# A change to a kernel

A Trainium2 kernel in raw Bass. Each change is traced through the code before it is run; then its result is given, and at the end why.

## The inputs

From the reference program:

~~~python
D_MODEL = 1024
BATCH = 1
SEQ = 256
DEPTH = 1
DEC_BATCH = 8
DEC_SEQ = 8
PAST_LEN = 2048
PAGE_SIZE = 128
MIX_W = D_MODEL
SSM_W = MIX_W // 2
SSM_CH = 16
SSM_GROUPS = SSM_W // SSM_CH
SSM_P = 64
N_HEADS = 8
V_DIM = (MIX_W - SSM_W) // N_HEADS
NOPE_DIM = 64
ROPE_DIM = 32
QK_DIM = NOPE_DIM + ROPE_DIM
Q_RANK = D_MODEL // 4
KV_RANK = D_MODEL // 8
D_IN = SSM_W + Q_RANK + KV_RANK + ROPE_DIM
ROPE_BASE = 10000.0
Q_BLOCK = 128
N_GROUPS = 4
EXPERTS_PER_GROUP = 8
N_EXPERTS = N_GROUPS * EXPERTS_PER_GROUP
TOP_K = 2
D_EXPERT = D_MODEL // 4
EPS = 1e-6
DT_MIN = 0.001
DT_MAX = 0.1
kernel_name = 'hymba_s5_mla_hier_moe_step'
~~~

The reference program's inputs, by name, type and shape:

~~~text
x_prompt: float32 [1, 256, 1024]
x_sample: float32 [8, 8, 1024]
cache_ckv: float32 [1, 160, 128, 128]
cache_krope: float32 [1, 160, 128, 32]
state_ssm_re: float32 [1, 8, 32, 64]
state_ssm_im: float32 [1, 8, 32, 64]
page_table: int32 [8, 16]
norm1_g: float32 [1, 1024]
w_in: float32 [1, 1024, 928]
ssm_a_re: float32 [1, 32, 64]
ssm_a_im: float32 [1, 32, 64]
ssm_log_dt: float32 [1, 32]
ssm_b_re: float32 [1, 32, 64, 16]
ssm_b_im: float32 [1, 32, 64, 16]
ssm_c_re: float32 [1, 32, 16, 64]
ssm_c_im: float32 [1, 32, 16, 64]
ssm_d: float32 [1, 512]
ssm_w_glu: float32 [1, 512, 512]
ssm_b_glu: float32 [1, 512]
q_norm_g: float32 [1, 256]
w_uq: float32 [1, 256, 8, 96]
kv_norm_g: float32 [1, 128]
w_uk: float32 [1, 128, 8, 64]
w_uv: float32 [1, 128, 8, 64]
qk_norm_q: float32 [1, 96]
qk_norm_k: float32 [1, 96]
out_norm_ssm: float32 [1, 512]
out_norm_attn: float32 [1, 512]
w_out: float32 [1, 1024, 1024]
norm2_g: float32 [1, 1024]
w_router_group: float32 [1, 1024, 4]
b_router_group: float32 [1, 4]
w_router_expert: float32 [1, 1024, 32]
b_router_expert: float32 [1, 32]
w_gate: float32 [1, 32, 1024, 256]
w_up: float32 [1, 32, 1024, 256]
w_down: float32 [1, 32, 256, 1024]
~~~

## The kernel

This version passes the check below. Parts that the changes do not touch are left out, as marked.

~~~python
import math
from contextlib import ExitStack
import numpy as np
import concourse.bass as bass
from concourse import mybir
ALU = mybir.AluOpType
ACT = mybir.ActivationFunctionType
AX = mybir.AxisListType.X
F32 = mybir.dt.float32
U32 = mybir.dt.uint32
I32 = mybir.dt.int32
P = 128
D = 1024
SEQ = 256
NB, NQ = 8, 8
NS = NB * NQ
T = SEQ + NS
TT = 3
TP = TT * P
KD = D // P
SSM_W, CH, GROUPS, SP = 512, 16, 32, 64
LT = GROUPS * SP // P
H, VD, NOPE, ROPE = 8, 64, 64, 32
HR = ROPE // 2
QK = NOPE + ROPE
QR, KR = 256, 128
ZW = QR + KR + ROPE
DIN = SSM_W + ZW
# ... lines 29 to 31 left out
NG, EG, NE, FE = 4, 8, 32, 256
# ... lines 33 to 51 left out
def shape_constants():
# ... lines 53 to 57 left out
    col("ident")[:] = np.eye(P)
# ... lines 59 to 78 left out
    col("valid")[:] = col("tok") < T
    col("beyond")[:] = np.where(col("tok") < T, 0.0, FAR)
    col("half")[:, 0] = p // SLOTS
    e = np.arange(8)
    col("early8")[:] = (e[None, :] < e[:, None]).reshape(1, 64)
    col("early4")[:] = (e[None, :4] < e[:4, None]).reshape(1, 16)
    col("even")[:] = (p[:, None] // SP) == ((p[None, :] // CH) % 2)
    col("quad")[:] = (p[:, None] // 32) == np.arange(4)[None, :]
    return c
# ... lines 88 to 94 stand in the diff
    ROW[_n] = (_at, _at + _w)
    _at += _w
NROW = _at
class Chain:
    def __init__(self, eng, sem):
# ... lines 100 to 106 left out
    def link(self, ins):
        self.inc(ins)
        self.sync()
        return ins
def build_program(nc, I, O):
    with ExitStack() as ctx:
# ... lines 113 to 115 left out
        def S(name):
            if name not in sems:
                sems[name] = ctx.enter_context(nc.semaphore(name))
            return sems[name]
# ... lines 120 to 125 left out
        xs_dram = nc.dram_tensor("normed_tokens", [T, D], F32).ap()
        lists_dram = nc.dram_tensor("slot_lists", [ROUNDS * SLOTS * NE, 4], F32).ap()
        y2_dram = nc.dram_tensor("expert_rows", [2 * T, D], F32).ap()
# ... lines 129 to 135 left out
        R = sb("region_ssm_then_ring", 18432)
        O1 = sb("region_projection_then_w_out", 8192)
        cst_early = O1[:, 7392:7392 + NCONST - LASTING]
        ident = C("ident")
        QT = sb("region_qT", 3072)
# ... lines 141 to 143 left out
        LP = sb("region_loop", 2560)
        uT = sb("uT", 4 * T)
# ... lines 146 to 149 left out
        vrow = sb("vector_rows", P)
# ... lines 151 to 153 left out
        ckvT = sb("ckv_new_T", TP)
        g_row = sb("gain_rows", KR + 2 * QK)
        par = sb("ssm_params", 16 * 16)
        small = sb("small", 160)
# ... lines 158 to 166 left out
        w_in = R[:, 0:KD * DIN].rearrange("p (k n) -> p k n", k=KD)
        bre, bim = R[:, 0:5120], R[:, 5120:10240]
# ... lines 169 to 178 left out
        qT = QT[:, 0:H * T].rearrange("p (h t) -> p h t", h=H)
# ... lines 180 to 186 left out
        bdr, bdi = LP[:, 0:512], LP[:, 512:1024]
# ... lines 188 to 203 left out
        def bc(ap, dim, n):
            shape = list(ap.shape)
            shape.insert(dim, n)
            return ap.unsqueeze(dim).to_broadcast(shape)
# ... lines 208 to 230 left out
        def gather_unit(pool, slot, b):
            off = bass.IndirectOffsetOnAxis(ap=page_idx[:, slot:slot + 1], axis=0)
            last = limit(pool, far_row, b)
            pool.indirect_dma_start(out=cache[slot], out_offset=None, in_=cache_rows, in_offset=off,
                                    bounds_check=last, oob_is_err=False).then_inc(S(f"pages{slot}"), 16)
            pool.indirect_dma_start(out=cachr[slot], out_offset=None, in_=rope_rows, in_offset=off,
                                    bounds_check=last, oob_is_err=False).then_inc(S(f"pages{slot}"), 16)
# ... lines 238 to 242 left out
        def pool_seq(pool, b, par, gather):
# ... lines 244 to 248 left out
            pool.tensor_tensor(f_4, bre[:, sl], f_sin, ALU.mult).then_inc(S("rotated"), 1)
# ... lines 250 to 308 left out
        def pe_tail(pe, t, par, part):
            if part == 0:
                wait(pe, "max_ready", t, 1)
                wait(pe, "lat_copied", t, 0)
                pe.transpose(ps[MB][:, 0:P], soft[:, 0:P], ident).then_inc(S("max_T"), 1)
# ... lines 314 to 316 left out
            if part == 2:
# ... lines 318 to 325 left out
                pe.matmul(ps[AB][0:NS, KR:KR + 1], ssum, C("ones")[:, 0:1], start=True, stop=True).then_inc(S("values_done"), 1)
            if part == 3:
                wait(pe, "lat_scaled", t, 1)
                pe.transpose(ps[MB][:, 256:384], olat[:, :], ident).then_inc(S("lat_T"), 1)
        def act_seq_(act, b, par, t):
            def copy_latents(g):
                wait(act, "c_transposed", b, g + 1)
                wait(act, "scored", b, 4 * (g - 1))
                act.activation(cT[g % 2], ps[TB][:, :], ACT.Copy).then_inc(S("c_copied"), 1)
            def square(n):
                wait(act, "keys_made", b, n + 1)
                wait(act, "summed", b, n - 1)
                act.activation(sq[n % 2], ps[n % 2][:, :], ACT.Square, scale=QK ** -0.5).then_inc(S("squared"), 1)
# ... lines 339 to 382 left out
        def act_olat(act, t):
            wait(act, "lat_T", t, 1)
            o = olT.rearrange("p (h b q) -> p h b q", h=H, b=NB)[:, :, bass.ds(t, 1), :]
            act.activation(o, ps[MB][:, 256:256 + NS].rearrange("p (h o q) -> p h o q", h=H, o=1), ACT.Copy).then_inc(S("lat_copied"), 1)
# ... lines 387 to 392 left out
        def ve_tail(ve, t, par, part):
            s64 = Ssb[par][0:NS, 1024:1088]
            if part == 0:
                scale_scores(ve, t, 1, par)
                ve.tensor_tensor(v3(s64, H), v3(s_new[0:NS, bass.ds(t * NS, NS)], H),
                                 bc(C("smask", NS)[:, bass.ds(t * NQ, NQ)], 1, H), ALU.add).then_inc(S("tail_dve"), 1)
# ... lines 399 to 402 left out
            if part == 2:
# ... lines 404 to 406 left out
                ve.tensor_scalar(sdiag, ident[0:NS, 0:NS], m64, None, ALU.mult).then_inc(S("diag_ready"), 1)
            if part == 3:
                wait(ve, "max_row", t, 1)
                s = v3(Ssb[par], 17)
                ve.tensor_tensor(s, s, bc(ps[MB][:, 128:128 + NS], 1, 17), ALU.subtract).then_inc(S("centred"), 1)
# ... lines 412 to 414 left out
            if part == 5:
                wait(ve, "values_done", t, 1)
                ve.reciprocal(rl, ps[AB][0:NS, KR:KR + 1]).then_inc(S("tail_dve"), 1)
                ve.wait_ge(S("tail_dve"), t * 3 + 3)
                wait(ve, "lat_T", t, 0)
                ve.tensor_scalar(olat[0:NS, :], ps[AB][0:NS, 0:KR], rl, None, ALU.mult).then_inc(S("lat_scaled"), 1)
        def ve_seq(ve, b, half, par, t):
# ... lines 422 to 432 left out
            def add_rope(u):
# ... lines 434 to 436 left out
                ve.tensor_tensor(ap, ap, bc(kr2[:, :], 2, H), ALU.add).then_inc(S("sums_ready"), 1)
# ... lines 438 to 485 left out
        def ve_states(ve, b):
            tsl = seq_slices(b)[2]
            wait(ve, "products", b, 1)
            ve.tensor_tensor(bre[:, tsl], f_1, f_3, ALU.subtract)
            ve.tensor_tensor(bim[:, tsl], f_t, f_f, ALU.add).then_inc(S("states"), 1)
# ... lines 491 to 494 left out
        def rounds(eng, seq):
            seq(0, 0, 0, None)
            def two_sequences(i):
                seq(i * 2 + 1, i, 1, i * 2)
                seq(i * 2 + 2, i + 1, 0, i * 2 + 1)
            pairs_from(eng, (NB - 2) // 2, two_sequences)
# ... lines 501 to 506 stand in the diff
            post_pool(pool)
        def pe_loop(pe):
            rounds(pe, lambda b, half, par, t: pe_seq(pe, b, half, par, t))
            post_pe(pe)
# ... lines 511 to 530 left out
        qrs = [ckvT[:, 0:256], g_row[:, 0:256]]
# ... lines 532 to 534 left out
        craw = R[:, 10496:11520].rearrange("p (a m e s) -> p a m e s", a=2, m=4, e=2)
        xst = R[:, 11520:12544].rearrange("p (a i e c) -> p a i e c", a=2, i=LT, e=2)
        junk = R[:, 14080:15104]
        rt = [R[:, 12544 + 384 * i:12544 + 384 * (i + 1)] for i in range(4)]
        qr4 = R[:, 14080:15104].rearrange("p (h e d) -> p h e d", h=H, e=4)
        ldt = small[:, 0:2]
        ms1, ms2, msq, msk = small[:, 2:5], small[:, 5:11], small[:, 16:40], small[:, 40:64]
        msA, msS, msH = small[:, 64:67], small[:, 67:70], small[:, 70:73]
        def prm(k):
            return par[:, 16 * k:16 * k + 16]
        (p_dt, p_mag, p_ang, p_k, p_th, p_f, p_sin, p_cos, p_lr, p_li, p_den, p_cr, p_ci, p_a, p_b,
         p_ab) = [prm(k) for k in range(16)]
        def vcol(name):
# ... lines 548 to 558 stand in the diff
        for name, b in order:
            nth[name] = (b, uses[b])
            uses[b] += 1
        pre_uses = list(uses)
        def fill(eng, name):
            b, n = nth[name]
            if n:
                eng.wait_ge(S(f"free{b}"), n)
            return ps[b]
        def filled(ins, name):
            ins.then_inc(S(f"full{nth[name][0]}"), 1)
        def read(eng, name):
            b, n = nth[name]
            eng.wait_ge(S(f"full{b}"), n + 1)
            return ps[b]
        def was_read(ins, name):
            return ins.then_inc(S(f"free{nth[name][0]}"), 1)
        def used(eng, name):
            b, n = nth[name]
            eng.wait_ge(S(f"free{b}"), n + 1)
# ... lines 579 to 616 left out
        first, second, routed, where, prod = rv(96), rv(96), rv(96), rv(96), rv(96)
# ... lines 618 to 632 left out
        def load_expert(sp, r, e, eh, s):
            sl = bass.ds(e, 1)
            need(sp, "gate_up_done", r * NE + e - 1)
            for a, name in enumerate(("w_gate", "w_up")):
                sp.dma_start(ring[s][:, 2048 * a:2048 * (a + 1)].rearrange("p (h x) -> p h x", h=2),
                             I[name][0][sl].rearrange("e (h p c) f -> (e p) h (c f)", h=2, c=4)).then_inc(S(f"gate_up_loaded{s}"), 16)
            need(sp, "down_done", r * NE + e - 1)
            sp.dma_start(ring[s][:, 4096:6144].rearrange("p (j n) -> p j n", j=2),
                         I["w_down"][0][sl].rearrange("e (j p) n -> (e p) j n", j=2)).then_inc(S(f"down_loaded{s}"), 16)
# ... lines 642 to 648 left out
        def post_sync(sp):
            wait(sp, "scored", NB - 1, 16)
            wait(sp, "summed", NB - 1, 16)
            sp.dma_start(w_glu, I["ssm_w_glu"][0].rearrange("(k p) n -> p k n", p=P)).then_inc(S("w_glu_loaded"), 16)
            wait(sp, "values_done", NB - 1, 1)
            sp.dma_start(g2row, I["norm2_g"].to_broadcast([P, D])).then_inc(S("g2_loaded"), 16)
            with nc.allow_non_contiguous_dma(reason="router weights"):
                used(sp, "y3")
                sp.dma_start(w_r[:, :].rearrange("p (k n) -> p k n", k=KD)[:, :, 0:NG],
                             I["w_router_group"][0].rearrange("(k p) n -> p k n", p=P)).then_inc(S("router_loaded"), 16)
                sp.dma_start(w_r[:, :].rearrange("p (k n) -> p k n", k=KD)[:, :, NG:],
                             I["w_router_expert"][0].rearrange("(k p) n -> p k n", p=P)).then_inc(S("router_loaded"), 16)
                sp.dma_start(b_r[:, 0:NG], I["b_router_group"].to_broadcast([P, NG])).then_inc(S("router_loaded"), 16)
                sp.dma_start(b_r[:, NG:], I["b_router_expert"].to_broadcast([P, NE])).then_inc(S("router_loaded"), 16)
            used(sp, "hf0")
            used(sp, "hf1")
            for a, (pn, sn) in enumerate((("re_p", "re_s"), ("im_p", "im_s"))):
                sp.dma_start(O[pn].rearrange("o (i e) p -> (o i) (e p)", e=2), hstates[0:LT, 256 * a:256 * a + P]).then_inc(S("outputs_stored"), 16)
# ... lines 667 to 693 left out
            for i in range(TT):
                n = P if i < 2 else NS
                for a in range(2):
                    sp.dma_start(R[0:n, 3072 * a + i * D:3072 * a + (i + 1) * D],
                                 y2_dram[a * T + i * P:a * T + i * P + n, :]).then_inc(S(f"rows{i}_back"), 16)
# ... lines 699 to 705 left out
        def post_pool(pool):
            wait(pool, "centred", NB - 1, 1)
            wait(pool, "values_done", NB - 1, 1)
            pool.memset(soT[:, :, T:TP], 0.0).then_inc(S("post_pads"), 1)
            used(pool, "s7")
            pool.memset(sqT[:, :, T:TP], 0.0).then_inc(S("post_pads"), 1)
# ... lines 712 to 734 left out
            def gather(r, e, eh, s):
# ... lines 736 to 738 left out
                last = limit(pool, 2 * T - 1, r * NE + e)
                pool.indirect_dma_start(out=Xg[s], out_offset=None, in_=xs_halves,
                                        in_offset=bass.IndirectOffsetOnAxis(ap=gsi[:, s:s + 1], axis=0),
                                        bounds_check=last, oob_is_err=False).then_inc(S(f"tokens{s}"), 16)
            def scatter(r, e, eh, s):
# ... lines 744 to 748 left out
                last = limit(pool, 4 * T - 1, r * NE + e)
                pool.indirect_dma_start(out=y2_halves, out_offset=bass.IndirectOffsetOnAxis(ap=gsi[:, 2 + s:3 + s], axis=0),
                                        in_=Yo[s], in_offset=None, bounds_check=last, oob_is_err=False).then_inc(S(f"scattered{s}"), 16)
# ... lines 752 to 769 left out
            pool.memset(small[0:1, 150:151], 0.0).then_inc(S("moe_done"), 1)
        def post_pe(pe):
# ... lines 772 to 820 left out
            for h in range(H):
# ... lines 822 to 825 left out
                v0, v1 = v[:, h * VD:(h + 1) * VD], v[:, 512 + h * VD:512 + (h + 1) * VD]
# ... lines 827 to 844 left out
            def out_proj(i, a):
                src, k0, n0 = (soT, 0, 512 * a) if a < 2 else (attT, 4, 512 * (a - 2))
# ... lines 847 to 919 left out
            def h_T(r, e, eh, s):
                pe.wait_ge(S("act_ready"), r * NE + e + 1)
                need(pe, "h_copied", r * NE + e)
                pe.transpose(ps[4][:, 0:P], hS, ident).then_inc(S("h_T"), 1)
# ... lines 924 to 955 left out
        def post_act(act):
            st = chain(act, "act_steps")
            def rsqrt(ap, src, scale):
                st.link(act.activation(ap, src, ACT.Ln, bias=EPS, scale=scale))
                return act.activation(ap, ap, ACT.Exp, scale=-0.5)
            wait(act, "states", NB - 1, 1)
            for a, src in enumerate((bre, bim)):
                last = v3(src, LT)[:, :, SEQ:T].rearrange("p i (b q) -> p b i q", b=NB)[:, :, :, NQ - 1]
                act.activation(v3(hlast[:, a * P:(a + 1) * P], NB), last, ACT.Copy).then_inc(S("last_states"), 1)
# ... lines 965 to 977 left out
            for h in range(H):
# ... lines 979 to 982 left out
                if h == 3:
                    act.wait_ge(S("glu_out"), 1)
                    used(act, "s7")
                    act.activation(sqT[:, :, 0:T], v3(yT, 4), ACT.Square, scale=0.25).then_inc(S("ssm_squared"), 1)
# ... lines 987 to 994 left out
            rsqrt(msA, msA, 1.0).then_inc(S("rs_att_ready"), 1)
# ... lines 996 to 998 left out
            for i in range(TT):
                act.wait_ge(S("h_ready"), i + 1)
                st.link(act.activation(junk_h, x[:, i * D:(i + 1) * D], ACT.Square, scale=1 / 32, accum_out=msH[:, i:i + 1]))
                rsqrt(msH[:, i:i + 1], msH[:, i:i + 1], 1.0).then_inc(S("rs2_ready"), 1)
# ... lines 1003 to 1008 left out
            def x_copy(r, e, s):
                act.wait_ge(S("x_T"), r * NE + e + 1)
                need(act, "gate_up_done", r * NE + e - 1)
                act.activation(XgT[s], ps[s][:, :], ACT.Copy).then_inc(S("x_copied"), 1)
# ... lines 1013 to 1016 left out
            def y_copy(r, e, eh, s):
                act.wait_ge(S("down_done"), r * NE + e + 1)
                need(act, f"scattered{s}", (r * (NE // 2) + eh) * 16)
                act.activation(Yo[s], ps[5 + s][:, :], ACT.Copy).then_inc(S("y_copied"), 1)
# ... lines 1021 to 1038 left out
        def post_ve(ve):
# ... lines 1040 to 1076 left out
            tt(soT[:, :, 0:T], v3(yT, 4), bc(gain4, 2, T), ALU.mult).then_inc(S("so_ready"), 1)
# ... lines 1078 to 1160 left out
            tt(v3(routed, TT), v3(routed, TT), bc(C("valid"), 2, NE), ALU.mult).then_inc(S("routed_ready"), 1)
# ... lines 1162 to 1173 left out
            tt(v3(tgi[:, :], 2), v3(tgt, 2), bc(C("beyond"), 1, 2), ALU.add).then_inc(S("list_rows_ready"), 1)
# ... lines 1175 to 1226 left out
        def _(sp):
            sp.dma_start(x[:, 0:D], I["x_prompt"][0, 0:P, :]).then_inc(S("x0_loaded"), 16)
            sp.dma_start(x[:, D:2 * D], I["x_prompt"][0, P:2 * P, :]).then_inc(S("x1_loaded"), 16)
            sp.dma_start(x[0:NS, 2 * D:3 * D], I["x_sample"].rearrange("b t d -> (b t) d")).then_inc(S("x2_loaded"), 16)
            sp.dma_start(cst[:, :], I["shape_constants"][:, 0:LASTING]).then_inc(S("constants_loaded"), 16)
            sp.dma_start(cst_early, I["shape_constants"][:, LASTING:]).then_inc(S("constants_loaded"), 16)
            with nc.allow_non_contiguous_dma(reason="small tables"):
                sp.dma_start(ldt[0:LT, :], I["ssm_log_dt"].rearrange("o (i e) -> (o i) e", e=2)).then_inc(S("log_dt_loaded"), 16)
                sp.dma_start(pgt[0:UP, :], I["page_table"].rearrange("b (h g) -> g (b h)", g=UP)).then_inc(S("pages_loaded"), 16)
# ... lines 1236 to 1241 stand in the diff
            for a, name in enumerate(("state_ssm_re", "state_ssm_im")):
                sp.dma_start(sraw[:, a * P:(a + 1) * P],
# ... lines 1244 to 1250 stand in the diff
                for a, name in enumerate(("ssm_c_re", "ssm_c_im")):
                    for e in range(2):
                        sp.dma_start(craw[:, a, :, e, :],
                                     I[name].rearrange("o (m g) c p -> (o g c) m p", m=4)).then_inc(S("c_loaded"), 16)
            sp.dma_start(g_row[:, 0:KR], I["kv_norm_g"].to_broadcast([P, KR])).then_inc(S("gains_loaded"), 16)
            sp.dma_start(g_row[:, KR:KR + QK], I["qk_norm_q"].to_broadcast([P, QK])).then_inc(S("gains_loaded"), 16)
            sp.dma_start(g_row[:, KR + QK:], I["qk_norm_k"].to_broadcast([P, QK])).then_inc(S("gains_loaded"), 16)
            sp.dma_start(w_uq[:, :, :], I["w_uq"][0].rearrange("(k p) h d -> p k (h d)", p=P)).then_inc(S("w_uq_loaded"), 16)
            sp.dma_start(w_uk[:, :], I["w_uk"][0].rearrange("r h d -> r (h d)")).then_inc(S("w_kv_loaded"), 16)
            sp.dma_start(w_uv[:, :], I["w_uv"][0].rearrange("r h d -> r (h d)")).then_inc(S("w_kv_loaded"), 16)
            sp.dma_start(lists_dram, I["empty_lists"]).then_inc(S("lists_emptied"), 16)
            sp.wait_ge(S("latents_ready"), 2)
            for i in range(2):
                sp.dma_start(O["ckv_p"][0, i], ckvn[:, i * KR:(i + 1) * KR]).then_inc(S("outputs_stored"), 16)
                sp.dma_start(O["kr_p"][0, i], krn[:, i * ROPE:(i + 1) * ROPE]).then_inc(S("outputs_stored"), 16)
            sp.dma_start(O["ckv_s"].rearrange("o b t r -> (o b t) r"), ckvn[0:NS, 2 * KR:]).then_inc(S("outputs_stored"), 16)
# ... lines 1267 to 1270 left out
            sp.dma_start(w_out, I["w_out"][0].rearrange("(k p) n -> p k n", p=P)).then_inc(S("w_out_loaded"), 16)
            post_sync(sp)
        @block.gpsimd
        def _(pool):
# ... lines 1275 to 1284 left out
            pool.memset(vrow[NS:P, :], 0.0).then_inc(S("pads_set"), 1)
            pool.wait_ge(S("pads_set"), 6)
            pool.wait_ge(S("page_rows_ready"), 1)
            for u in range(4):
                gather_unit(pool, u, 0)
            pool_loop(pool)
# ... lines 1291 to 1297 stand in the diff
            pe.transpose(b[:, 128:256], sraw[:, 0:P], ident)
            filled(pe.transpose(b[:, 256:384], sraw[:, P:2 * P], ident), "vec")
            for i in range(TT):
                pe.wait_ge(S("xn_ready"), i + 1)
                for g in range(2):
                    b = fill(pe, f"xT{2 * i + g}")
                    for k in range(4):
                        c = i * D + (4 * g + k) * P
                        ins = pe.transpose(b[:, k * P:(k + 1) * P], xn[:, c:c + P], ident)
                    filled(ins, f"xT{2 * i + g}")
# ... lines 1308 to 1336 stand in the diff
                for m in range(4):
# ... lines 1338 to 1343 stand in the diff
                for i in range(TT):
                    ins = pe.transpose(b[:, i * P:(i + 1) * P], cqn[:, i, k * P:(k + 1) * P], ident)
                filled(ins, f"cq{k}")
            pe.wait_ge(S("latents_ready"), 2)
            b = fill(pe, "ckvT")
# ... lines 1349 to 1354 stand in the diff
            for i in range(TT):
                for g, (lo, hi) in enumerate(((0, 512), (512, 768))):
                    b = fill(pe, f"q{i}{g}")
                    for k in range(2):
                        ins = pe.matmul(b[:, 0:hi - lo], cqT[:, k, i * P:(i + 1) * P], w_uq[:, k, lo:hi],
                                        start=(k == 0), stop=(k == 1))
                    filled(ins, f"q{i}{g}")
            pe.wait_ge(S("w_kv_loaded"), 32)
            used(pe, "ckvT")
            for i in range(TT):
                b = fill(pe, f"k{i}")
                filled(pe.matmul(b[:, :], ckvT[:, i * P:(i + 1) * P], w_uk[:, :], start=True, stop=True), f"k{i}")
# ... lines 1367 to 1382 stand in the diff
                    b = fill(pe, f"{what}{h}")
                    for i in range(TT):
                        ins = pe.transpose(b[0:QK, i * P:(i + 1) * P], src[:, i, h, :], ident)
                    filled(ins, f"{what}{h}")
            for g in range(2):
                b = fill(pe, f"uk{g}")
                for h in range(4):
                    c = (4 * g + h) * NOPE
                    ins = pe.transpose(b[0:NOPE, h * P:(h + 1) * P], w_uk[:, c:c + NOPE], ident)
                filled(ins, f"uk{g}")
            b = fill(pe, "qr")
            pe.wait_ge(S("q_rope_spread"), 1)
            for h in range(H):
                ins = pe.transpose(b[:, h * NS:(h + 1) * NS], qr4[0:NS, h].rearrange("p e d -> p (e d)"), ident[0:NS, 0:NS])
            filled(ins, "qr")
            used(pe, "uk1")
            used(pe, "uk0")
            for h in range(H):
                used(pe, f"qT{h}")
                used(pe, f"kT{h}")
            b = fill(pe, "qa")
            for h in range(H):
                ins = pe.matmul(b[:, h * NS:(h + 1) * NS], w_ukT[0:NOPE, h, :], qT[0:NOPE, h, SEQ:T], start=True, stop=True)
            filled(ins, "qa")
            b = fill(pe, "sn")
            for h in range(H):
                ins = pe.matmul(b[0:NS, h * NS:(h + 1) * NS], kT[0:QK, h, SEQ:T], qT[0:QK, h, SEQ:T], start=True, stop=True)
            filled(ins, "sn")
# ... lines 1411 to 1414 left out
        def _(act):
            st = chain(act, "act_steps")
            def rsqrt(ap, scale=1.0):
                st.link(act.activation(ap, ap, ACT.Ln, bias=EPS, scale=scale))
                return act.activation(ap, ap, ACT.Exp, scale=-0.5)
# ... lines 1420 to 1423 left out
            rsqrt(ms1).then_inc(S("rs1_ready"), 1)
            used(act, "vec")
            act.activation(p_dt, vcol("log_dt"), ACT.Exp).then_inc(S("pole_exps_ready"), 1)
# ... lines 1427 to 1431 left out
            for m in range(4):
                b = read(act, f"u{m}")
                was_read(act.activation(uT[:, m * T:(m + 1) * T], b[:, 0:T], ACT.Copy), f"u{m}")
            for i in range(TT):
                b = read(act, f"z{i}")
                was_read(act.activation(z[:, i, :], b[:, 0:ZW], ACT.Copy), f"z{i}")
                used(act, f"z{i}")
                st.inc(act.activation(junk[:, 0:QR], z[:, i, 0:QR], ACT.Square, scale=1 / 16, accum_out=ms2[:, i:i + 1]))
                st.inc(act.activation(junk[:, QR:QR + KR], z[:, i, QR:QR + KR], ACT.Square, scale=KR ** -0.5,
# ... lines 1441 to 1446 stand in the diff
                    o = O1[:, i * 768 + lo:i * 768 + hi]
                    was_read(act.activation(o, b[:, 0:hi - lo], ACT.Copy), f"q{i}{g}")
            for i in range(TT):
                b = read(act, f"k{i}")
                was_read(act.activation(kk[:, i, :, 0:NOPE], v3(b[:, :], H), ACT.Copy), f"k{i}")
            for i in range(2):
                b = read(act, f"v{i}")
                was_read(act.activation(v[:, i * 512:(i + 1) * 512], b[:, :], ACT.Copy), f"v{i}")
            act.wait_ge(S("q_rotated"), 1)
            act.activation(QT[:, 0:2304], O1[:, 0:2304], ACT.Square, scale=QK ** -0.5).then_inc(S("qk_squared"), 1)
            act.wait_ge(S("k_filled"), 1)
# ... lines 1458 to 1471 stand in the diff
            act_loop(act)
        @block.vector
        def _(ve):
            st = chain(ve, "dve_steps")
            ve.wait_ge(S("log_dt_loaded"), 16)
            ve.tensor_copy(v3(vrow[0:LT, :], 2), bc(ldt[0:LT, :], 2, SP)).then_inc(S("log_dt_spread"), 1)
# ... lines 1478 to 1483 left out
            b = read(ve, "vec")
            st.inc(ve.tensor_copy(st0[:, :], b[:, 128:384]))
            was_read(ve.tensor_copy(vec[:, :], b[:, 0:NROW]), "vec")
            used(ve, "vec")
            for i in range(6):
                b = read(ve, f"xT{i}")
                k0, t0 = 4 * (i % 2), (i // 2) * P
                was_read(ve.tensor_tensor(nT[:, k0:k0 + 4, t0:t0 + P], v3(b[:, :], 4),
                                          bc(vcol("norm1_g")[:, k0:k0 + 4], 2, P), ALU.mult), f"xT{i}")
            b = read(ve, "page")
            was_read(ve.tensor_scalar(page_all[:, :], b[:, 0:16], float(PAGE // RUN), C("pgrow"), ALU.mult, ALU.add), "page")
            used(ve, "page")
            ve.tensor_copy(page_idx[:, :], page_all[:, 0:4]).then_inc(S("page_rows_ready"), 1)
            ar, ai = vcol("ssm_a_re"), vcol("ssm_a_im")
# ... lines 1498 to 1530 left out
            t = [v3(rt[i][:, 0:256], LT) for i in range(4)]
            crb, cib = bc(p_cr, 2, CH), bc(p_ci, 2, CH)
            st.inc(ve.tensor_tensor(t[0], crb, braw[:, 0], ALU.mult))
            st.inc(ve.tensor_tensor(t[1], cib, braw[:, 1], ALU.mult))
            st.inc(ve.tensor_tensor(t[2], crb, braw[:, 1], ALU.mult))
            st.inc(ve.tensor_tensor(t[3], cib, braw[:, 0], ALU.mult))
            st.sync()
            for e in range(2):
# ... lines 1539 to 1544 stand in the diff
            b = read(ve, "ct0")
            was_read(ve.tensor_tensor(v3(CT[:, 0:512], 4), v3(b[:, :], 4), bc(C("even"), 1, 4), ALU.mult), "ct0")
# ... lines 1547 to 1552 stand in the diff
                ve.tensor_scalar(cqn[:, i, :], z[:, i, 0:QR], ms2[:, i:i + 1], None, ALU.mult).then_inc(S("cq_ready"), 1)
            for i in range(TT):
                ins = ve.scalar_tensor_tensor(out=ckvn[:, i * KR:(i + 1) * KR], in0=z[:, i, QR:QR + KR],
                                              scalar=ms2[:, 3 + i:4 + i], in1=g_row[:, 0:KR], op0=ALU.mult, op1=ALU.mult)
                if i < 2:
# ... lines 1558 to 1565 left out
                st.sync()
                st.inc(ve.tensor_tensor(out1, t[0], t[1], ALU.subtract))
                ve.tensor_tensor(out2, t[2], t[3], ALU.add).then_inc(sem, 1)
            kr3 = v3(krn[:, :], TT)
            zr = z[:, :, QR + KR:ZW]
# ... lines 1571 to 1586 stand in the diff
            t = [r.rearrange("p (i h d) -> p i h d", i=TT, h=H) for r in rt]
            rotate(q[:, :, :, NOPE:NOPE + HR], q[:, :, :, NOPE + HR:], bc(cos3, 2, H), bc(sin3, 2, H), t,
                   q[:, :, :, NOPE:NOPE + HR], q[:, :, :, NOPE + HR:], S("q_rotated"))
            ve.tensor_copy(kk[:, :, :, NOPE:], bc(kr3, 2, H)).then_inc(S("k_filled"), 1)
            ve.wait_ge(S("qk_squared"), 1)
            ve.tensor_reduce(msq, v3(QT[:, 0:2304], 24), AX, ALU.add).then_inc(S("qk_sums_ready"), 1)
            ve.wait_ge(S("qk_squared"), 2)
# ... lines 1594 to 1608 stand in the diff
            for name, dst, rows in (("qr", qrp, P), ("qa", qa, P), ("sn", s_new, NS)):
                b = read(ve, name)
                o = dst[0:rows, :].rearrange("p (b h t) -> p h b t", b=NB, h=H)
                was_read(ve.tensor_copy(o, b[0:rows, :].rearrange("p (h b t) -> p h b t", h=H, b=NB)), name)
            ve_loop(ve)
_INS = ["x_prompt", "x_sample", "cache_ckv", "cache_krope", "state_ssm_re", "state_ssm_im", "page_table", "norm1_g",
        "w_in", "ssm_a_re", "ssm_a_im", "ssm_log_dt", "ssm_b_re", "ssm_b_im", "ssm_c_re", "ssm_c_im", "ssm_d",
        "ssm_w_glu", "ssm_b_glu", "q_norm_g", "w_uq", "kv_norm_g", "w_uk", "w_uv", "qk_norm_q", "qk_norm_k",
        "out_norm_ssm", "out_norm_attn", "w_out", "norm2_g", "w_router_group", "b_router_group", "w_router_expert",
        "b_router_expert", "w_gate", "w_up", "w_down"]
_OUTS = [("y_p", (1, SEQ, D)), ("y_s", (NB, NQ, D)), ("ckv_p", (1, 1, SEQ // PAGE, PAGE, KR)),
         ("kr_p", (1, 1, SEQ // PAGE, PAGE, ROPE)), ("re_p", (1, 1, GROUPS, SP)), ("im_p", (1, 1, GROUPS, SP)),
         ("ckv_s", (1, NB, NQ, KR)), ("kr_s", (1, NB, NQ, ROPE)), ("re_s", (1, NB, GROUPS, SP)), ("im_s", (1, NB, GROUPS, SP))]
# ... lines 1622 to 1628 left out
def kernel(**inputs):
# ... lines 1630 to 1634 left out
    arrays, I, O = {}, {}, {}
    for name in _INS:
        a = _np.ascontiguousarray(inputs[name])
        arrays[f"in_{name}"] = a
        I[name] = nc.dram_tensor(f"in_{name}", a.shape, _mybir.dt.from_np(a.dtype), kind="ExternalInput").ap()
    a = shape_constants()
    arrays["in_shape_constants"] = a
    I["shape_constants"] = nc.dram_tensor("in_shape_constants", a.shape, _mybir.dt.from_np(a.dtype), kind="ExternalInput").ap()
    a = empty_lists()
    arrays["in_empty_lists"] = a
    I["empty_lists"] = nc.dram_tensor("in_empty_lists", a.shape, _mybir.dt.from_np(a.dtype), kind="ExternalInput").ap()
    for name, shape in _OUTS:
        O[name] = nc.dram_tensor(f"out_{name}", shape, F32, kind="ExternalOutput").ap()
# ... lines 1648 to 1650 left out
~~~

## The check

Each version is built for the chip and then run in the instruction-level simulator with its race detector on. The run must end, and the outputs must be finite and agree with the reference within bounds. A version can fail by a data race, a semaphore race, a deadlock, NaN or inf, wrong values, a read of memory that it has not written, or a refusal by the build. The simulator fills memory that was never written with NaN and refuses most reads of bytes that still belong to an earlier tile.

## Change 1, to the kernel above

~~~diff
--- before.py
+++ after.py
@@ -88,7 +88,8 @@
 def empty_lists():
     return np.full((ROUNDS * SLOTS * NE, 4), FAR, np.float32)
 _ROWS = [("log_dt", 16), ("norm1_g", 8), ("ssm_d", 4), ("ssm_b_glu", 4), ("q_norm_g", 2), ("out_norm_ssm", 4),
-         ("out_norm_attn", 4), ("ssm_a_re", 16), ("ssm_a_im", 16)]
+         ("out_norm_attn", 4), ("ssm_a_re", 16), ("ssm_a_im", 16),
+         ("qk_norm_q", 1), ("qk_norm_k", 1)]
 ROW = {}
 _at = 0
 for _n, _w in _ROWS:
@@ -501,6 +502,7 @@
             seq(NB - 1, NB // 2 - 1, 1, NB - 2)
         def pool_loop(pool):
             pool.wait_ge(S("pole_exps_ready"), 2)
+            used(pool, "bu30")
             used(pool, "bu31")
             used(pool, "qr")
             rounds(pool, lambda b, half, par, t: pool_seq(pool, b, par, t is not None and not (isinstance(b, int) and b == NB - 1)))
@@ -548,11 +550,15 @@
             a, b = ROW[name]
             return vec[:, a:b]
         order = [("vec", 6), ("xT0", 0), ("xT1", 1), ("xT2", 2), ("xT3", 3), ("xT4", 4), ("xT5", 5),
-                 ("page", 7), ("ct0", 6), ("u0", 0), ("u1", 1), ("u2", 2), ("u3", 3),
-                 ("z0", 4), ("z1", 5), ("z2", 7), ("ct1", 6), ("bd0", 0), ("bd1", 1), ("cq0", 2), ("cq1", 3),
-                 ("ckvT", 4), ("q00", 5), ("q01", 6), ("q10", 7), ("q11", 0), ("q20", 1), ("q21", 2),
-                 ("k0", 3), ("k1", 4), ("k2", 5), ("v0", 6), ("v1", 7)]
-        order += [(f"bu{i}", i % 8) for i in range(2 * LT)]
+                 ("page", 7), ("u0", 0), ("u1", 1), ("u2", 2), ("u3", 3), ("ct0", 6), ("ct1", 7),
+                 ("z0", 4), ("z1", 5), ("z2", 0), ("bd0", 1), ("bd1", 2)]
+        def bu_groups(m):
+            return [f"bu{2 * (4 * m + j) + a}" for a in range(2) for j in range(4)]
+        order += [(name, n) for n, name in enumerate(bu_groups(0))]
+        order += [("cq0", 2), ("cq1", 3), ("ckvT", 4)]
+        order += [(name, n) for m in range(1, 4) for n, name in enumerate(bu_groups(m))]
+        order += [("q00", 5), ("q01", 6), ("q10", 7), ("q11", 0), ("q20", 1), ("q21", 2),
+                  ("k0", 3), ("k1", 4), ("k2", 5), ("v0", 6), ("v1", 7)]
         order += [(f"qT{h}", h) for h in range(8)] + [(f"kT{h}", h) for h in range(8)]
         order += [("uk0", 0), ("uk1", 1), ("qr", 2), ("qa", 3), ("sn", 4)]
         nth, uses = {}, [0] * 8
@@ -1236,6 +1242,10 @@
             for name in ("norm1_g", "ssm_d", "ssm_b_glu", "q_norm_g", "out_norm_ssm", "out_norm_attn"):
                 a, b = ROW[name]
                 sp.dma_start(vrow[a:b, :], I[name].rearrange("o (r p) -> (o r) p", p=P)).then_inc(S("rows_loaded"), 16)
+            for name in ("qk_norm_q", "qk_norm_k"):
+                a, b = ROW[name]
+                sp.dma_start(vrow[a:b, 0:QK], I[name]).then_inc(S("rows_loaded"), 16)
+                sp.dma_start(vrow[a:b, QK:P], I[name][:, 0:P - QK]).then_inc(S("rows_loaded"), 16)
             for name in ("ssm_a_re", "ssm_a_im"):
                 a, b = ROW[name]
                 sp.dma_start(vrow[a:b, :], I[name].rearrange("o (i e) p -> (o i) (e p)", e=2)).then_inc(S("rows_loaded"), 16)
@@ -1244,7 +1254,7 @@
                              I[name].rearrange("o b (i e) p -> (o b i) (e p)", e=2)).then_inc(S("rows_loaded"), 16)
             for k0 in (0, 4):
                 sp.dma_start(w_in[:, k0:k0 + 4, :],
-                             I["w_in"][0, k0 * P:(k0 + 4) * P, :].rearrange("(k p) n -> p k n", p=P)).then_inc(S("w_in_loaded"), 16)
+                             I["w_in"][0, k0 * P:(k0 + 4) * P, :].rearrange("(k p) n -> p k n", p=P)).then_inc(S(f"w_in_loaded{k0 // 4}"), 16)
             with nc.allow_non_contiguous_dma(reason="64-byte rows of the input matrices"):
                 for a, name in enumerate(("ssm_b_re", "ssm_b_im")):
                     sp.dma_start(braw[:, a], I[name].rearrange("o (i e) p c -> (o e p) i c", e=2)).then_inc(S("b_loaded"), 16)
@@ -1291,7 +1301,7 @@
         @block.tensor
         def _(pe):
             pe.wait_ge(S("constants_loaded"), 32)
-            pe.wait_ge(S("rows_loaded"), 16 * 10)
+            pe.wait_ge(S("rows_loaded"), 16 * 14)
             pe.wait_ge(S("log_dt_spread"), 1)
             b = fill(pe, "vec")
             pe.transpose(b[:, 0:NROW], vrow[0:NROW, :], ident[0:NROW, 0:NROW])
@@ -1308,29 +1318,28 @@
             pe.wait_ge(S("page_table_ready"), 1)
             b = fill(pe, "page")
             filled(pe.matmul(b[:, 0:16], C("pgsel", UP), pgf[0:UP, 0:16], start=True, stop=True), "page")
-            pe.wait_ge(S("c_loaded"), 64)
-            def c_transposes(a):
-                b = fill(pe, f"ct{a}")
-                for m in range(4):
-                    ins = pe.transpose(b[:, m * P:(m + 1) * P], craw[:, a, m].rearrange("p e s -> p (e s)"), ident)
-                filled(ins, f"ct{a}")
-            c_transposes(0)
-            pe.wait_ge(S("w_in_loaded"), 32)
             for i in range(6):
                 used(pe, f"xT{i}")
             for m in range(4):
                 b = fill(pe, f"u{m}")
                 for k in range(KD):
+                    if m == 0 and k % 4 == 0:
+                        pe.wait_ge(S(f"w_in_loaded{k // 4}"), 16)
                     ins = pe.matmul(b[:, 0:T], w_in[:, k, m * P:(m + 1) * P], nT[:, k, 0:T],
                                     start=(k == 0), stop=(k == KD - 1))
                 filled(ins, f"u{m}")
+            pe.wait_ge(S("c_loaded"), 64)
+            for a in range(2):
+                b = fill(pe, f"ct{a}")
+                for m in range(4):
+                    ins = pe.transpose(b[:, m * P:(m + 1) * P], craw[:, a, m].rearrange("p e s -> p (e s)"), ident)
+                filled(ins, f"ct{a}")
             for i in range(TT):
                 b = fill(pe, f"z{i}")
                 for k in range(KD):
                     ins = pe.matmul(b[:, 0:ZW], nT[:, k, i * P:(i + 1) * P], w_in[:, k, SSM_W:DIN],
                                     start=(k == 0), stop=(k == KD - 1))
                 filled(ins, f"z{i}")
-            c_transposes(1)
             pe.wait_ge(S("b_spread"), 4)
             for a in range(2):
                 b = fill(pe, f"bd{a}")
@@ -1338,6 +1347,16 @@
                     ins = pe.transpose(b[:, m * P:(m + 1) * P],
                                        xst[:, a, 4 * m:4 * m + 4].rearrange("p i e c -> p (i e c)"), ident)
                 filled(ins, f"bd{a}")
+            used(pe, "bd0")
+            used(pe, "bd1")
+            used(pe, "u3")
+            def input_products(m):
+                for n, name in enumerate(bu_groups(m)):
+                    bd, j = (bdr, bdi)[n // 4], 32 * (n % 4)
+                    b = fill(pe, name)
+                    filled(pe.matmul(b[:, 0:T], bd[j:j + 32, m * P:(m + 1) * P], uT[j:j + 32, m * T:(m + 1) * T],
+                                     start=True, stop=True), name)
+            input_products(0)
             pe.wait_ge(S("cq_ready"), 3)
             for k in range(2):
                 b = fill(pe, f"cq{k}")
@@ -1349,6 +1368,8 @@
             for i in range(TT):
                 ins = pe.transpose(b[:, i * P:(i + 1) * P], ckvn[:, i * KR:(i + 1) * KR], ident)
             filled(ins, "ckvT")
+            for m in range(1, 4):
+                input_products(m)
             used(pe, "cq0")
             used(pe, "cq1")
             pe.wait_ge(S("w_uq_loaded"), 16)
@@ -1367,16 +1388,6 @@
             for i in range(2):
                 b = fill(pe, f"v{i}")
                 filled(pe.matmul(b[:, :], ckvT[:, i * P:(i + 1) * P], w_uv[:, :], start=True, stop=True), f"v{i}")
-            used(pe, "bd0")
-            used(pe, "bd1")
-            used(pe, "u3")
-            for i in range(LT):
-                m, j = i // 4, 32 * (i % 4)
-                for a, bd in enumerate((bdr, bdi)):
-                    name = f"bu{2 * i + a}"
-                    b = fill(pe, name)
-                    filled(pe.matmul(b[:, 0:T], bd[j:j + 32, m * P:(m + 1) * P], uT[j:j + 32, m * T:(m + 1) * T],
-                                     start=True, stop=True), name)
             for what, src, ready in (("qT", q, "q_ready"), ("kT", kk, "k_ready")):
                 pe.wait_ge(S(ready), 1)
                 for h in range(H):
@@ -1441,6 +1452,9 @@
                                       accum_out=ms2[:, 3 + i:4 + i]))
                 st.sync()
             rsqrt(ms2).then_inc(S("rs_latent_ready"), 1)
+            for i in range(LT):
+                b = read(act, f"bu{2 * i}")
+                was_read(act.activation(bre[:, i * T:(i + 1) * T], b[:, 0:T], ACT.Copy), f"bu{2 * i}")
             for i in range(TT):
                 for g, (lo, hi) in enumerate(((0, 512), (512, 768))):
                     b = read(act, f"q{i}{g}")
@@ -1458,14 +1472,8 @@
             for i in range(TT):
                 used(act, f"k{i}")
             act.activation(KT[:, 0:2304], O1[:, 2304:4608], ACT.Square, scale=QK ** -0.5).then_inc(S("qk_squared"), 1)
-            act.wait_ge(S("qk_sums_ready"), 1)
-            rsqrt(msq).then_inc(S("rs_qk_ready"), 1)
             act.wait_ge(S("qk_sums_ready"), 2)
-            rsqrt(msk).then_inc(S("rs_qk_ready"), 1)
-            for i in range(LT):
-                for a, dst in enumerate((bre, bim)):
-                    b = read(act, f"bu{2 * i + a}")
-                    was_read(act.activation(dst[:, i * T:(i + 1) * T], b[:, 0:T], ACT.Copy), f"bu{2 * i + a}")
+            rsqrt(small[:, 16:64]).then_inc(S("rs_qk_ready"), 1)
             for h in range(H):
                 b = read(act, f"kT{h}")
                 was_read(act.activation(kT[0:QK, h, :], b[0:QK, 0:T], ACT.Copy), f"kT{h}")
@@ -1539,6 +1547,9 @@
                 r = slice(64 * e, 64 * e + 64)
                 ve.tensor_tensor(xst[r, 0, :, e, :], t[0][r], t[1][r], ALU.subtract).then_inc(S("b_spread"), 1)
                 ve.tensor_tensor(xst[r, 1, :, e, :], t[2][r], t[3][r], ALU.add).then_inc(S("b_spread"), 1)
+            for a, dst in ((0, bdr), (1, bdi)):
+                b = read(ve, f"bd{a}")
+                was_read(ve.tensor_copy(dst, b[:, :]), f"bd{a}")
             for a in range(2):
                 s = v3(st0[:, a * P:(a + 1) * P], NB)
                 st.inc(ve.tensor_tensor(s, s, bc(p_mag, 1, NB), ALU.mult))
@@ -1547,6 +1558,11 @@
             b = read(ve, "ct1")
             was_read(ve.scalar_tensor_tensor(out=v3(CT[:, 512:1024], 4), in0=v3(b[:, :], 4), scalar=-1.0,
                                              in1=bc(C("even"), 1, 4), op0=ALU.mult, op1=ALU.mult), "ct1")
+            def input_copies(first, last):
+                for i in range(4 * first, 4 * last):
+                    b = read(ve, f"bu{2 * i + 1}")
+                    was_read(ve.tensor_copy(bim[:, i * T:(i + 1) * T], b[:, 0:T]), f"bu{2 * i + 1}")
+            input_copies(0, 1)
             ve.wait_ge(S("rs_latent_ready"), 1)
             ve.wait_ge(S("gains_loaded"), 48)
             for i in range(TT):
@@ -1571,16 +1587,15 @@
             ve.wait_ge(S("b_spread"), 4)
             rotate(zr[:, :, 0:HR], zr[:, :, HR:ROPE], cos3, sin3, [v3(r[:, 0:TT * HR], TT) for r in rt],
                    kr3[:, :, 0:HR], kr3[:, :, HR:], S("latents_ready"))
-            st.link(ve.scalar_tensor_tensor(out=g_row[:, KR:KR + QK], in0=g_row[:, KR:KR + QK], scalar=QK ** -0.5,
-                                            in1=g_row[:, KR + QK:], op0=ALU.mult, op1=ALU.mult))
-            for a, dst in ((0, bdr), (1, bdi)):
-                b = read(ve, f"bd{a}")
-                was_read(ve.tensor_copy(dst, b[:, :]), f"bd{a}")
+            for o, gq, gk in ((g_row[:, KR:KR + QK], g_row[:, KR:KR + QK], g_row[:, KR + QK:]),
+                              (vcol("qk_norm_q"), vcol("qk_norm_q"), vcol("qk_norm_k"))):
+                st.link(ve.scalar_tensor_tensor(out=o, in0=gq, scalar=QK ** -0.5, in1=gk, op0=ALU.mult, op1=ALU.mult))
             for k in range(2):
                 b = read(ve, f"cq{k}")
                 was_read(ve.tensor_scalar(cqT[:, k, :], b[:, 0:TP], vcol("q_norm_g")[:, k:k + 1], None, ALU.mult), f"cq{k}")
             b = read(ve, "ckvT")
             was_read(ve.tensor_copy(ckvT[:, :], b[:, 0:TP]), "ckvT")
+            input_copies(1, 4)
             for i in range(TT):
                 used(ve, f"q{i}1")
             ve.wait_ge(S("latents_ready"), 2)
@@ -1594,15 +1609,16 @@
             ve.tensor_reduce(msk, v3(KT[:, 0:2304], 24), AX, ALU.add).then_inc(S("qk_sums_ready"), 1)
             ve.wait_ge(S("rs_qk_ready"), 1)
             qf, kf = v3(O1[:, 0:2304], 24), v3(O1[:, 2304:4608], 24)
-            st.link(ve.tensor_tensor(qf, qf, bc(msq, 2, QK), ALU.mult))
-            ve.tensor_tensor(qf, qf, bc(g_row[:, KR:KR + QK], 1, 24), ALU.mult).then_inc(S("q_ready"), 1)
-            ve.wait_ge(S("rs_qk_ready"), 2)
+            ve.tensor_tensor(qf, qf, bc(msq, 2, QK), ALU.mult).then_inc(S("q_ready"), 1)
+            ve.wait_ge(S("q_ready"), 1)
+            rope_gain = g_row[0:NS, KR + NOPE:KR + QK]
+            for e in range(4):
+                ins = ve.tensor_tensor(qr4[0:NS, :, e], q[0:NS, 2, :, NOPE:], bc(rope_gain, 1, H), ALU.mult)
+            ins.then_inc(S("q_rope_spread"), 1)
             ve.tensor_tensor(kf, kf, bc(msk, 2, QK), ALU.mult).then_inc(S("k_ready"), 1)
-            ve.wait_ge(S("q_ready"), 1)
-            ve.tensor_copy(qr4[0:NS], bc(q[0:NS, 2, :, NOPE:], 2, 4)).then_inc(S("q_rope_spread"), 1)
             for h in range(H):
                 b = read(ve, f"qT{h}")
-                was_read(ve.tensor_copy(qT[0:QK, h, :], b[0:QK, 0:T]), f"qT{h}")
+                was_read(ve.tensor_scalar(qT[0:QK, h, :], b[0:QK, 0:T], vcol("qk_norm_q")[0:QK], None, ALU.mult), f"qT{h}")
             for g in range(2):
                 b = read(ve, f"uk{g}")
                 was_read(ve.tensor_copy(w_ukT[0:NOPE, 4 * g:4 * g + 4, :], v3(b[0:NOPE, :], 4)), f"uk{g}")
~~~

### Trace

1. Hunks in order.
- `_ROWS` gains two one-row entries.
- `pool_loop` adds `used(pool, "bu30")`.
- `order` gives new banks to ct1, z2, bd0, bd1 and moves the `bu` groups ahead of q/k/v.
- Sync adds four row loads and splits `w_in_loaded`.
- PE waits for 224 on `rows_loaded`, moves both `ct` and splits the `bu` products.
- ACT copies even `bu` early and runs one rsqrt over `small[:, 16:64]`.
- DVE moves the `bd` copies, copies odd `bu`, folds the gain into a `vec` column, and changes `q_ready`, `qr4` and the `qT` copy.

2. Rows. The old widths sum to 74, so the new rows are 74 and 75 and NROW is 76. `b[:, 0:NROW]` ends below column 128, where the state transposes start. Row loads number 6 + 4 + 2 + 2 = 14, and 14·16 = 224 matches the wait. Columns 0:96 and 96:128 of both rows are written, so the transpose reads no unwritten byte. `vrow[NS:P]` is also memset by Pool. Rows 64 to 73 of `ssm_a_im` already lie in that range, so the new rows share their ordering; the lines before that memset are left out. The declaration of `vec` is left out too, but `vec[:, :]` is copied from `b[:, 0:NROW]`.

3. Bank ordinals, run by hand:
- Bank 0: xT0, u0, z2, bu0, bu8, bu16, bu24, q11.
- Bank 1: xT1, u1, bd0, bu2, bu10, bu18, bu26, q20.
- Bank 2: xT2, u2, bd1, bu4, cq0, bu12, bu20, bu28, q21.
- Bank 3: xT3, u3, bu6, cq1, bu14, bu22, bu30, k0.
- Bank 4: xT4, z0, bu1, ckvT, bu9, bu17, bu25, k1.
- Bank 5: xT5, z1, bu3, bu11, bu19, bu27, q00, k2.
- Bank 6: vec, ct0, bu5, bu13, bu21, bu29, q01, v0.
- Bank 7: page, ct1, bu7, bu15, bu23, bu31, q10, v1.

PE issues u, ct0, ct1, z, bd, group 0, cq, ckvT, groups 1 to 3, q, k, v. That agrees with the list on every bank. Each `fill` needs the previous reader, so `free` increments by two engines on one bank stay ordered.

4. Can the first group deadlock? bu0 needs free0 ≥ 3 (xT0, u0, z2), where ACT supplies z2. bu2 and bu4 need the `bd` copies, which DVE now makes right after `b_spread`. bu5 and bu7 need ct0 and ct1, which DVE reads before `input_copies(0, 1)`. PE issued both `ct` before `bd`, and they need only vec and page freed. ACT raises `rs_latent_ready` before its first `bu` read. The circle does not close.

5. The middle trip. cq0 needs free2 ≥ 4, so bu4, copied by ACT. cq1 needs bu6, and ckvT needs bu1, copied by DVE before `rs_latent_ready` is awaited. bu12 needs cq0 read, bu14 needs cq1 and bu9 needs ckvT; DVE reads all three before `input_copies(1, 4)`. ACT stands at bu8 meanwhile and owes DVE nothing. In the last trip, q00 needs bu27, q01 needs bu29 and q10 needs bu31, all DVE; q11 needs bu24 from ACT. ACT reaches q after bu30, and DVE reaches `used(ve, "q01")` after bu31. Progress holds.

6. Do early `bre`/`bim` copies overwrite live data? `w_in` is R[0:7424], inside bre/bim. Its last readers are the z matmuls. PE issues those before bu0, and the Trainium skill's TensorE page says MATMULs start and complete in program order, so full0 for bu0 follows them. `craw`, `xst`, `rt` and `junk` start at 10496, above 10240.

7. `bdr`, `bdi` occupy LP[0:1024] and are now written before DVE reads z. Does z lie there? Its definition is left out. O1 between 4608 and 7392 has 2784 columns, exactly z 1248 + cqn 768 + cqT 768, which suggests z is there but does not prove it. Nothing printed puts a live buffer in LP.

8. Input products. n//4 selects bdr or bdi and n%4 selects the row strip; `bu{2(4m+j)+a}` lands in slot i = 4m+j of bre or bim. Consecutive matmuls use different row tiles, but in different banks. The removed waits on bd0, bd1 and u3 reappear before group 0. Pool now waits for bu30 (ACT evens) and bu31 (DVE odds); both queues are FIFO, so each covers its half.

9. `w_in_loaded0` and `w_in_loaded1` are waited at m=0, k=0 and k=4, each to 16 from one DMA, before the first read of each half. No printed line uses the old name.

10. Gain algebra. Old q carried q_gain·k_gain·QK^-0.5 on each d. Now `qT` multiplies partition d by the same product from `vec`, and `qa`, `sn` and prefill read qT. `qr4` bypasses qT, but is multiplied by `g_row[0:NS, 192:224]`, the rope part. Shapes are [64, 8, 32] on all three operands. The loop over e fills all four copies, and the last one carries the increment. Both products are closed by `st.link`; `gains_loaded` 48 is awaited earlier. A [96, 1] fp32 scalar with one PSUM input is legal.

11. rsqrt. msq is 16:40 and msk 40:64, so one call covers both. ACT finishes both squares before awaiting sums 2; DVE awaits rs only after both reduces. `rs_qk_ready` needs only 1 and no printed line awaits 2. DVE awaits `q_ready` before re-reading q, so the read after write is fenced. kT copies over KT come after sums 2, hence after the reduce.

12. Weighing. No printed fault survives. The riskiest access is the early copy into bre over `w_in`, closed by `read(act, f"bu{2 * i}")` behind PE order. The residue is unseen aliasing of LP and the unseen ordering of the `vrow` memset. The forecast is a pass.

Verdict before the run: it passes the check (chance of passing: 83 in 100).

### Result

The version passed the check.

## Why change 1 passed

A near version failed with a semaphore race:

~~~text
SemaphoreRace: PE (I-1088) waits for semaphore $107 w_in_loaded >= 16, which can be met by SP (I-73) (incremented it to 16) and also by SP (I-74) (incremented it to 32): on hardware the wait may pass after either.
~~~

From that version to this one:

~~~diff
--- before.py
+++ after.py
@@ -1255,5 +1255,5 @@
             for k0 in (0, 4):
                 sp.dma_start(w_in[:, k0:k0 + 4, :],
-                             I["w_in"][0, k0 * P:(k0 + 4) * P, :].rearrange("(k p) n -> p k n", p=P)).then_inc(S("w_in_loaded"), 16)
+                             I["w_in"][0, k0 * P:(k0 + 4) * P, :].rearrange("(k p) n -> p k n", p=P)).then_inc(S(f"w_in_loaded{k0 // 4}"), 16)
             with nc.allow_non_contiguous_dma(reason="64-byte rows of the input matrices"):
                 for a, name in enumerate(("ssm_b_re", "ssm_b_im")):
@@ -1325,5 +1325,5 @@
                 for k in range(KD):
                     if m == 0 and k % 4 == 0:
-                        pe.wait_ge(S("w_in_loaded"), 16 * (k // 4 + 1))
+                        pe.wait_ge(S(f"w_in_loaded{k // 4}"), 16)
                     ins = pe.matmul(b[:, 0:T], w_in[:, k, m * P:(m + 1) * P], nT[:, k, 0:T],
                                     start=(k == 0), stop=(k == KD - 1))
~~~

The change lets the `u0` products start when the first half of `w_in` has landed, instead of waiting for both halves. That is the easiest place to break. It holds because each half has its own semaphore: the load carries `S(f"w_in_loaded{k0 // 4}")` and PE runs `pe.wait_ge(S(f"w_in_loaded{k // 4}"), 16)` at k = 0 and k = 4 of m = 0. Only one DMA can meet each wait.

The near version kept one name for both loads and waited for `16 * (k // 4 + 1)`, so 16 and then 32. Its message says the wait for 16 can be met by I-73 or by I-74. The second DMA's completion could therefore release matmuls that read the first half. The deciding rule stands in the message and in the Trainium skill's DMA page: DMAs need not finish in issue order, and two in flight sharing a semaphore can pass an intermediate count early, even by mixed partial increments. On a chip that could give stale weights; not run.

The kernel before the change also shared the name, but `pe.wait_ge(S("w_in_loaded"), 32)` asked for the full total, which both DMAs must supply.

The trace in hindsight. The forecast was right. Step 9 decided it: each of the two semaphores is "waited at m=0, k=0 and k=4, each to 16 from one DMA", which is exactly what the near version lacked, though the step did not say that the loads may finish out of order. Step 12 named the early copy into `bre` as riskiest; step 6 closes that one by PE order.

Recounted: 74 + 2 = 76 rows, 14 · 16 = 224, 8 · 928 = 7424, and the eight bank lists agree with `order`.

Steps 2 and 7 rested on left-out lines: the `vrow` memset's ordering, the declaration of `vec`, and what shares LP. The pass settles these for the simulator only.

To carry over. When one wait for several DMAs is split so that work can start after the first, check that each partial wait has a semaphore which only its own DMA increments; on a shared one a wait is safe only if every increment that it does not count is ordered after the wait or after the increments that it counts, and the full total leaves none uncounted.
